# A change to a kernel

A Trainium2 kernel in raw Bass. Each change is traced through the code before it is run; then its result is given, and at the end why.

## The inputs

From the reference program:

~~~python
D_MODEL = 1024
BATCH = 1
SEQ = 512
DEPTH = 1
MIX_WIDTH = D_MODEL
ATT_WIDTH = MIX_WIDTH // 2
POOL_WIDTH = MIX_WIDTH - ATT_WIDTH
HEAD_DIM = 64
N_Q_HEADS = ATT_WIDTH // HEAD_DIM
N_KV_HEADS = 2
Q_PER_KV = N_Q_HEADS // N_KV_HEADS
KV_WIDTH = N_KV_HEADS * HEAD_DIM
Q_BLOCK = 128
GRID_W = 64
AXIS_ROPE_DIM = HEAD_DIM // 2
ROPE_THETA = 10000.0
POOL_WINDOWS = (2, 4, 8, 16)
N_POOL_GROUPS = len(POOL_WINDOWS)
POOL_GROUP_DIM = POOL_WIDTH // N_POOL_GROUPS
IN_PROJ_WIDTH = ATT_WIDTH + 2 * KV_WIDTH + POOL_WIDTH
D_FF = 2816
CONV_W = 3
N_MOD = 6
EPS = 1e-6
N_HEADS_A = 8
N_HEADS_B = 8
WIDTH_A = N_HEADS_A * HEAD_DIM
WIDTH_B = N_HEADS_B * HEAD_DIM
ROPE_DIM = HEAD_DIM // 4
ROPE_THETA_2 = 500000.0
IDX_HEADS = 8
IDX_DIM = 64
TOPK_MAX = 256
BLOCK_Q = 128
D_FF_2 = 4 * D_MODEL
IN_SPLITS = (WIDTH_A, WIDTH_A, WIDTH_A,
             WIDTH_B, WIDTH_B, WIDTH_B,
             IDX_HEADS * IDX_DIM, IDX_DIM,
             IDX_HEADS,
             D_MODEL, D_MODEL)
def setup_inputs(seed=0):
    out = dict(first_inputs(seed))
    for name, value in second_inputs(seed + 1).items():
        if name != "x":
            out[name + "_2"] = value
    return out
def setup_inputs(seed=0):
    import zlib
    import numpy as np
    out = dict(_drawn_inputs(seed))
    spreads = {}
    factors = {'b_ada': 3.509,
     'norm1_g': 7.035,
     'q_norm_g': 8.0,
     'k_norm_g': 8.0,
     'norm2_g': 5.074,
     'conv_b': 22.076,
     'b_ada_2': 17.155,
     'g_pre_mix_2': 8.0,
     'g_post_mix_2': 8.0,
     'g_pre_ffn_2': 8.0,
     'g_post_ffn_2': 8.0}
    for name, (base, spread) in spreads.items():
        noise = np.random.default_rng([zlib.crc32(name.encode()), seed]).standard_normal(out[name].shape)
        drawn = base * np.exp(spread * noise) if base else spread * noise
        out[name] = __import__('jax').numpy.asarray(drawn.astype(out[name].dtype))
    for name, factor in factors.items():
        out[name] = (out[name] * factor).astype(out[name].dtype)
    return out
~~~

## The kernel

This version passes the check below. Parts that the changes do not touch are left out, as marked.

~~~python
from contextlib import ExitStack
import numpy as np
import concourse.bass as bass
from concourse import mybir
F32 = mybir.dt.float32
F32R = mybir.dt.float32r
ALU = mybir.AluOpType
ACT = mybir.ActivationFunctionType
AX = mybir.AxisListType.X
T = 512
D = 1024
FF1 = 2816
FF2 = 4096
EPS = 1e-6
LOW = -1e38
TAKEN = -3e38
# ... lines 17 to 23 left out
    def transpose(self, *a, **k):
        return lambda e: e.transpose(*a, **k)
    def activation(self, *a, **k):
        return lambda e: e.activation(*a, **k)
    def tensor_copy(self, *a, **k):
        return lambda e: e.tensor_copy(*a, **k)
    def tensor_tensor(self, *a, **k):
        return lambda e: e.tensor_tensor(*a, **k)
    def tensor_scalar(self, *a, **k):
        return lambda e: e.tensor_scalar(*a, **k)
    def scalar_tensor_tensor(self, *a, **k):
        return lambda e: e.scalar_tensor_tensor(*a, **k)
    def tensor_reduce(self, *a, **k):
        return lambda e: e.tensor_reduce(*a, **k)
# ... lines 38 to 54 left out
class Tok:
    def __init__(self, sem, value):
        self.sem, self.value = sem, value
class Queue:
    def __init__(self, sem):
        self.sem, self.ops, self.count, self.seen = sem, [], 0, {}
    def wait(self, *toks):
        for t in toks:
            if t is not None and self.seen.get(id(t.sem), 0) < t.value:
                self.seen[id(t.sem)] = t.value
                self.ops.append(lambda e, t=t: e.wait_ge(t.sem, t.value))
    def raw(self, fn):
        self.ops.append(fn(BOUND))
    def do(self, fn, *toks):
        self.wait(*toks)
        self.count += 1
        ins = fn(BOUND)
        self.ops.append(lambda e: ins(e).then_inc(self.sem, 1))
        return self.last()
    def last(self):
# ... lines 75 to 78 left out
class Loads:
    def __init__(self, sem):
        self.sem, self.count = sem, 0
    def start(self, q, dst, src):
        self.count += 16
        q.ops.append(lambda e: e.dma_start(dst, src).then_inc(self.sem, 16))
        return Tok(self.sem, self.count)
class Buf:
    def __init__(self, ring, i):
# ... lines 88 to 100 stand in the diff
def constants():
    i = np.arange(128)
    ident = np.eye(128, dtype=np.float32)
# ... lines 104 to 124 left out
    on = (d < 16)[:, None]
# ... lines 126 to 139 left out
def program(nc, ctx, made, a, specs):
# ... lines 141 to 144 left out
    def sb(name, shape, dt=F32):
        return once(name, lambda: nc.sbuf_tensor(name, shape, dt))
    def sem(name):
        return once(name, lambda: nc.semaphore(name))
    XT = sb("XT", [128, 8, T])
    HH = sb("HH", [128, 8, T], F32R)
    HL = sb("HL", [128, 8, T], F32R)
# ... lines 152 to 154 left out
    ZR = sb("ZR", [128, 16384], F32R)
    ZF = sb("ZF", [128, 4096])
    SC = sb("SC", [128, 5120])
    CST = sb("CST", [128, 704])
    ROT = sb("ROT", [128, 2, T])
    RB = sb("RB", [128, T])
    VT = sb("VT", [128, 342])
    ONES = sb("ONES", [128, 128])
    MOD = sb("MOD", [128, 12, 8])
    CA = sb("CA", [128, 16])
    GS = sb("GS", [128, 4, 8])
    WI = sb("WI", [128, 3, 8])
# ... lines 167 to 169 left out
    IDN, BD, CAUS, STR, STN = (CST[:, 128 * i:128 * i + 128] for i in range(5))
    EDGE = CST[:, 640:704]
    banks = [once(f"B{i}", lambda i=i: nc.psum_tensor(f"B{i}", [128, 512], F32)) for i in range(8)]
    P, A, V, G, S = (Queue(sem(n)) for n in ("s_pe", "s_act", "s_dve", "s_pool", "s_sp"))
    main, sring, tring, oring = Ring(banks), Ring([]), Ring([]), Ring([])
    def slot(i, n=1):
        return SC[:, 512 * i:512 * (i + n)]
    def now():
        return [q.last() for q in (P, A, V, G)]
# ... lines 179 to 185 stand in the diff
        if tables[0] != name:
            tables[0] = name
            A.raw(lambda e: e.preload_act_table_set(name))
    def mm(out, l, r, start, stop, last=False):
        fn = lambda e: e.matmul(out, l, r, start=start, stop=stop)
        return P.do(fn) if last else P.raw(fn)
    def mm3(out, lh, ll, rh, rl, start, stop, last=False):
        mm(out, lh, rh, start, False)
        mm(out, lh, rl, False, False)
        return mm(out, ll, rh, False, stop, last)
    wload = [Loads(sem(f"s_w{i}")) for i in range(2)]
    wstate = {"n": 0, "log": [], "raw": {}, "conv": {}, "used": {}}
    def w_load(i):
        if i >= len(specs):
            return
        for t in wstate["conv"].get(i - 2, wstate.get("raw_free", ())):
            S.wait(t)
        nk, nn, segs = specs[i]
        dst = RAW[:, i % 2, 0:nk * nn].rearrange("p (k n) -> p k n", k=nk)
        for d, s in segs(dst):
            tok = wload[i % 2].start(S, d, s)
        wstate["raw"][i] = tok
    def w_split(i):
        if i >= len(specs):
            return
        n = specs[i][0] * specs[i][1]
        r, h, l = RAW[:, i % 2, 0:n], WH[:, i % 2, 0:n], WL[:, i % 2, 0:n]
        ta = A.do(lambda e: e.activation(h, r, ACT.Copy), wstate["raw"][i], wstate["used"].get(i - 2))
        tg = G.do(lambda e: e.tensor_tensor(l, r, h.bitcast(F32), ALU.subtract), ta)
        wstate["conv"][i] = (ta, tg)
    class Slab:
        pass
    def slab(nk, nn, segs):
        i = wstate["n"]
        wstate["n"] += 1
        wstate["log"].append((nk, nn, segs))
        w = Slab()
        w.i = i
        w.h = WH[:, i % 2, 0:nk * nn].rearrange("p (k n) -> p k n", k=nk)
        w.l = WL[:, i % 2, 0:nk * nn].rearrange("p (k n) -> p k n", k=nk)
        w.done = lambda t: wstate["used"].__setitem__(i, t)
        if specs:
            w_load(i + 2)
            w_split(i + 1)
            P.wait(*wstate["conv"][i])
        return w
    def plain(src, k0, nk, n0, nn=256):
        return nk, nn, lambda dst: [(dst, src[128 * k0:128 * (k0 + nk), n0:n0 + nn]
                                     .rearrange("(k p) n -> p k n", p=128))]
    def parts(src, cols):
        def segs(dst):
            at, out = 0, []
            for c0, n in cols:
                out.append((dst[:, :, at:at + n], src[:, c0:c0 + n].rearrange("(k p) n -> p k n", p=128)))
                at += n
            return out
        return 8, sum(n for _, n in cols), segs
    def feature(w, col, xh, xl, ks, ready=(), n0=0):
        b = main.take()
        P.wait(*b.free)
        P.wait(*ready)
        o = b.ap[:, 0:T - n0]
        for j, k in enumerate(ks):
            t = mm3(o, w.h[:, k, col:col + 128], w.l[:, k, col:col + 128], xh(j)[:, n0:T], xl(j)[:, n0:T],
# ... lines 250 to 255 stand in the diff
        for b in bs:
            P.wait(*b.free)
        for i, b in enumerate(bs):
            for k in range(8):
                P.wait(hi[k])
# ... lines 261 to 263 left out
        for i, b in enumerate(bs):
            for k in range(8):
                P.wait(lo[k])
# ... lines 267 to 282 stand in the diff
    t_eps = V.do(lambda e: e.memset(EPSC[:, :], EPS))
    t_vt = l_v.start(S, VT[:, :], a["vecs"])
    t_c = l_c.start(S, CST[:, :], a["consts"][:, 0:704])
# ... lines 286 to 288 left out
    use_tables("silu_and_others")
    t_ca = A.do(lambda e: e.activation(CA[:, :], VT[:, 0:16], ACT.Silu), t_vt)
    use_tables("natural_log_exp_and_others")
    cw = lambda i, ch: VT[:, (128, 172, 248)[i] + ch:(129, 173, 249)[i] + ch]
    cb = lambda ch: VT[:, 84 + ch:85 + ch]
    vec = lambda c, n=8: VT[:, c:c + n]
    early = [ZF[:, 1024 * i:1024 * i + 1024] for i in range(2)] + [slot(2 + 2 * i, 2) for i in range(4)]
    ACC = [ZF[:, 2048:3072], ZF[:, 3072:4096]]
    l_ada = [Loads(sem(f"s_ada{i}")) for i in range(6)]
    ada_order = [(j, k) for j in (1, 0, 2, 3, 4, 5, 6, 7, 8, 9, 10, 11) for k in range(8)]
    EARLY = 16
    mods, ada_bufs, ada_used, acc_free = {}, {}, {}, [None, None]
    def ada_load(n):
        if n < len(ada_order):
            j, k = ada_order[n]
            i = n % 6 if n < EARLY else n % 2
            S.wait(ada_used.get(i))
# ... lines 306 to 308 left out
    def ada_sum(j, t):
        acc = ACC[j % 2]
        for half in range(2):
            b = main.take()
            P.wait(t, t_c, *b.free)
            for i in range(4):
                tp = P.do(lambda e: e.transpose(b.ap[:, 128 * i:128 * i + 128],
# ... lines 316 to 320 left out
        bias = vec(16 + 8 * j) if j < 6 else vec(292 + 8 * (j - 6))
        mods[j] = V.do(lambda e: e.tensor_tensor(MOD[:, j, :], MOD[:, j, :], bias, ALU.add), tr, t_vt)
    def ada():
        pend, t = None, None
        for n, (j, k) in enumerate(ada_order):
            i, tok = ada_bufs.pop(n)
            src, acc = early[i], ACC[j % 2]
# ... lines 328 to 330 left out
            else:
                t = V.do(lambda e: e.scalar_tensor_tensor(out=acc, in0=src, scalar=c, in1=acc, op0=ALU.mult,
                                                          op1=ALU.add), tok, t)
            ada_used[i] = t
# ... lines 335 to 341 stand in the diff
            if pend and (k == 2 or n < EARLY):
                ada_sum(*pend)
                pend = None
# ... lines 345 to 351 left out
    def ada_steps(n):
        for _ in range(n):
            next(ada_gen, None)
    for n in range(6):
        ada_load(n)
    xt = [None] * 8
    P.wait(t_c)
    for k in range(8):
        b = main.take()
        P.wait(*b.free)
        for q in range(4):
            P.wait(t_x[q])
# ... lines 364 to 370 left out
    def root(bank, tok, inv, y, tmp, v, free_y, free_v):
# ... lines 372 to 374 left out
        t3 = V.do(lambda e: e.tensor_scalar(v, bank, inv, EPS, ALU.mult, ALU.add), t1, *free_v)
        t4 = V.do(lambda e: e.tensor_tensor(tmp, y, y, ALU.mult), t2)
        t5 = V.do(lambda e: e.scalar_tensor_tensor(out=tmp, in0=tmp, scalar=-0.5, in1=v, op0=ALU.mult, op1=ALU.mult),
# ... lines 378 to 388 stand in the diff
                self.tok = A.do(lambda e: e.activation(self.acc, ap, ACT.Square), tok, *self.start)
                self.free = self.start
            else:
# ... lines 392 to 397 left out
            if k == 7:
                b = self.b = main.take()
                P.wait(self.tok, *b.free)
                mm(b.ap[:, :], ONES[:, :], self.acc, True, False)
                P.wait(self.last)
# ... lines 403 to 408 stand in the diff
            self.b.done(tb)
            return t
    def gains(row, gcol, sc, tok):
        return V.do(lambda e: e.scalar_tensor_tensor(out=GS[:, row, :], in0=MOD[:, sc, :], scalar=1.0, in1=vec(gcol),
                                                     op0=ALU.add, op1=ALU.mult), tok, t_vt)
    def modulate(nrm, sh, t_rb, tok):
        free = now()
        V.wait(t_rb)
        prods, his, los = [], [], []
        for k in range(8):
            prods.append(V.do(lambda e: e.tensor_tensor(slot(k), slot(k), RB[:, :], ALU.mult), nrm.xg[k]))
            his.append(A.do(lambda e: e.activation(HH[:, k, :], slot(k), ACT.Identity, bias=MOD[:, sh, k:k + 1]),
                            prods[k], tok, *free))
        for k in range(8):
            los.append(V.do(lambda e: e.scalar_tensor_tensor(out=HL[:, k, :], in0=slot(k), scalar=MOD[:, sh, k:k + 1],
                                                             in1=HH[:, k, :].bitcast(F32), op0=ALU.add,
                                                             op1=ALU.subtract), his[k], *free))
        return his, los
    def split(t_ap, hi, lo, tok, *free):
        th = A.do(lambda e: e.activation(hi, t_ap, ACT.Copy), tok, *free)
        tl = G.do(lambda e: e.tensor_tensor(lo, t_ap, hi.bitcast(F32), ALU.subtract), th, *free)
        return th, tl
    def split_bank(bank, hi, lo, tok, *free, scale=1.0):
        th = A.do(lambda e: e.activation(hi, bank, ACT.Copy, scale=scale), tok, *free)
        if scale == 1.0:
            tl = V.do(lambda e: e.tensor_tensor(lo, bank, hi.bitcast(F32), ALU.subtract), th, *free)
        else:
            tl = V.do(lambda e: e.scalar_tensor_tensor(out=lo, in0=bank, scalar=scale, in1=hi.bitcast(F32),
                                                       op0=ALU.mult, op1=ALU.subtract), th, *free)
        return th, tl
    def rope(src, mask, hi, lo, t1, t2, toks, free, n0=0):
        cos, sin = ROT[:, 0, n0:T], ROT[:, 1, n0:T]
        ta = V.do(lambda e: e.stream_shuffle(t1, src, mask), *toks)
        tb = V.do(lambda e: e.tensor_tensor(t2, src, cos, ALU.mult), t_rot)
        tc = G.do(lambda e: e.tensor_tensor(t1, t1, sin, ALU.mult), ta, t_rot)
# ... lines 444 to 464 stand in the diff
                active.remove(g)
    KH, KL = ZR[:, 0:512], ZR[:, 512:1024]
    VH, VL = ZR[:, 1024:1536], ZR[:, 1536:2048]
# ... lines 468 to 470 left out
    w_in = a["w_in"][0]
    class Part:
        pass
    def q_slab(c):
        def segs(dst):
            out = []
            for half in range(2):
                src = w_in[:, 256 * half + 64 * c:256 * half + 64 * c + 128].rearrange("(k p) n -> p k n", p=128)
                for j in range(2):
                    out.append((dst[:, :, 128 * j + 64 * half:128 * j + 64 * half + 64], src[:, :, 64 * j:64 * j + 64]))
            return out
        return 8, 256, segs
    w = slab(*q_slab(0))
    bq = feature2(w, h_ready)
    base = now()
    qksets = Ring([(slot(0), slot(1), slot(2)), (slot(6), slot(7), slot(8))], *base)
    def qk_norm(bk, gcol, hi, lo, res):
        st = qksets.take()
# ... lines 489 to 494 left out
        P.wait(t, *b2.free)
# ... lines 496 to 502 left out
        _, res.tok = rope(s3, SWAP16, hi, lo, s1, s2, (tu,), base)
        st.done(*res.tok)
    qs = {}
    kpart = Part()
    def start_q(c, bk):
        q = qs[c] = Part()
        q.ap = ZR[:, 2048 + 1024 * c:3072 + 1024 * c]
        active.append(qk_norm(bk, 340, q.ap[:, 0:512], q.ap[:, 512:1024], q))
# ... lines 511 to 529 stand in the diff
    def turn(p, tok, pt, b, nblk):
        tb = tring.take()
        P.wait(tok, *tb.free)
# ... lines 533 to 544 left out
    def weigh(pt, vh, vl, toks, causal):
        o = oring.take()
        P.wait(*toks, *o.free)
# ... lines 548 to 552 left out
        o.tok = t
        return o
    cur = {}
    def back(p, tok, c, half, blk, nblk, vh, vl, vtok, causal, out):
        if blk == 0:
            cur["pt"], cur["toks"] = ptring.take(), []
        pt, toks = cur["pt"], cur["toks"]
        tb = turn(p, tok, pt, blk, nblk)
        yield
        toks += turned(tb, pt)
        if blk == 3:
# ... lines 564 to 583 stand in the diff
        th = A.do(lambda e: e.activation(MAH[r, c, :], o.ap[r, :], ACT.Copy), o.tok, *base)
        yield
        tl = V.do(lambda e: e.tensor_tensor(MAL[r, c, :], o.ap[r, :], MAH[r, c, :].bitcast(F32), ALU.subtract), th, *base)
        o.done(tl)
        mix_toks.extend((th, tl))
    def unit1(c, half, blk):
        q = qs[c]
        r = slice(64 * half, 64 * half + 64)
        sbk = sring.take()
        P.wait(*q.tok, *kpart.tok, *sbk.free)
# ... lines 594 to 596 left out
        st = stat.take()
# ... lines 598 to 601 left out
        t = A.do(lambda e: e.activation(p.ap, sbk.ap[:, :], ACT.Exp, bias=st.ap[:, 1:2], scale=0.125,
                                        accum_out=st.ap[:, 2:3]), t, *p.free)
        sbk.done(t)
        yield
        t = V.do(lambda e: e.reciprocal(st.ap[:, 3:4], st.ap[:, 2:3]), t)
        t = V.do(lambda e: e.tensor_scalar(p.ap, p.ap, st.ap[:, 3:4], None, ALU.mult), t)
        st.done(t)
# ... lines 609 to 640 stand in the diff
        this, other, w = PB, PC, 2
        while w < (2, 4, 8, 16)[g]:
            q = w // 2
# ... lines 644 to 655 left out
        pooled[g] = (m, t)
    def pool_out(g):
        m, tm = pooled[g]
        wb = wpool.take()
        S.wait(*wb.free)
        tw = l_wp[g % 3].start(S, wb.ap, a["w_pool"][0, g])
        b = main.take()
        P.wait(tm, tw, *b.free)
        t = mm(b.ap[:, :], wb.ap, m, True, True, True)
# ... lines 665 to 676 stand in the diff
        def segs(dst):
            out = [(dst[64 * i:64 * i + 64, 0:4, :],
                    src[256 * i:256 * i + 256, n0:n0 + 256].rearrange("(c r) n -> r c n", r=64)) for i in range(2)]
# ... lines 680 to 683 left out
    while 4 not in mods:
        ada_steps(1)
    nrm = Norm(0, gains(0, 72, 4, mods[4]))
# ... lines 687 to 714 left out
        s.tok = t
# ... lines 716 to 726 left out
    def up1(c0, n):
        h = hid.take()
        h.toks, h.n = [], n
        for p in range(0, n, 2):
            gates = []
            w = slab(*plain(w_up, 0, 8, 128 * (c0 + p)))
            for i, bk in enumerate(both(w, c0 + p == 0)):
# ... lines 734 to 740 stand in the diff
                s = conv(bk, 22 + c0 + p + i)
                g = gates[i]
                t = V.do(lambda e: e.tensor_tensor(s.ap, s.ap, g.ap, ALU.mult), s.tok, g.tok)
                g.done(t)
                k = p + i
                t = split(s.ap, h.ap[:, 512 * k:512 * k + 512], h.ap[:, 4096 + 512 * k:4608 + 512 * k], t, *h.free)
# ... lines 747 to 753 stand in the diff
            w = slab(*plain(src, c0, h.n, 256 * p))
            for i in range(2):
# ... lines 756 to 762 left out
        while 5 not in mods:
# ... lines 764 to 774 left out
    nrm = Norm(0, gains(0, 128 + 88, 7, mods[7]))
# ... lines 776 to 781 left out
    S.wait(*now())
    t_rot = l_rot.start(S, ROT[:, :, :], a["consts"][:, 704 + 2 * T:704 + 4 * T].rearrange("p (a n) -> p a n", a=2))
    h_ready = modulate(nrm, 6, t_rb, mods[6])
    base = now()
    w_in2 = a["w_in_2"][0]
    OBH = ZR[:, 0:2048].rearrange("p (c n) -> p c n", c=4)
    OBL = ZR[:, 2048:4096].rearrange("p (c n) -> p c n", c=4)
    KIH, KIL = ZR[:, 4096:4608], ZR[:, 4608:5120]
    qkring = Ring([ZR[:, 5120 + 2048 * i:7168 + 2048 * i] for i in range(2)], *base)
    VP = ZR[:, 9216:11264]
    ptring = Ring([ZR[:, 11264:15360]], *base)
# ... lines 793 to 820 stand in the diff
            t = split_bank(bk.ap[:, :], hi, lo, bk.tok, *q.free, scale=scale)
# ... lines 822 to 834 stand in the diff
            tb, t = rope(bk.ap[:, :], SWAP8, q.ap[:, 1024 * i:1024 * i + 512], q.ap[:, 1024 * i + 512:1024 * i + 1024],
                         *st.ap, (bk.tok, *st.free), q.free)
            bk.done(tb)
# ... lines 838 to 844 stand in the diff
    bki, bwi = feature2(w, h_ready)
    st = rsets.take()
    tb, t_ki = rope(bki.ap[:, :], SWAP8, KIH, KIL, *st.ap, (bki.tok, *st.free), base)
    bki.done(tb)
    st.done(*t_ki)
# ... lines 850 to 914 stand in the diff
            v = MSK[:, o:o + 128 * blk]
            t1 = V.do(lambda e: e.tensor_scalar(v, v, IDX_SCALE, None, ALU.mult), t_isc[blk])
# ... lines 917 to 921 left out
        for _ in range(TOPK // 8):
            for blk in (1, 2, 3):
                v = MSK[:, moff[blk]:moff[blk] + 128 * (blk + 1)]
                t = V.do(lambda e: e.max(M8[:, blk - 1, :], v), t_isc[blk])
                t_isc[blk] = V.do(lambda e: e.match_replace(v, M8[:, blk - 1, :], v, TAKEN), t)
# ... lines 927 to 949 stand in the diff
    vh = lambda c: lambda j: VP[:, 1024 * (c % 2) + 128 * j:1024 * (c % 2) + 128 * j + 128]
# ... lines 951 to 974 stand in the diff
        yield from back(r, t, c, half, blk, blk + 1, vh(c), vl(c), lambda: vtoks["b", c], True, outb)
    def outb(o, c, half):
# ... lines 977 to 986 left out
    def outa(o, c, half):
# ... lines 988 to 991 left out
        o.done(t)
        oa_toks.append(t)
# ... lines 994 to 1026 stand in the diff
    OAH = ZR[:, 4096:6144].rearrange("p (c n) -> p c n", c=4)
    OAL = ZR[:, 6144:8192].rearrange("p (c n) -> p c n", c=4)
    MGH = ZR[:, 8192:12288].rearrange("p (c n) -> p c n", c=8)
# ... lines 1030 to 1064 left out
    Y = ZF[:, :].rearrange("p (c n) -> p c n", c=8)
# ... lines 1066 to 1068 left out
    nrm = Norm()
    yt = [None] * 8
    for p in range(4):
        w = slab(*plain(a["w_out_2"][0], 0, 8, 256 * p))
        for i in range(2):
# ... lines 1074 to 1076 left out
                w.done(bk.tok)
            nrm.add(bk.ap[:, :], bk.tok)
            yt[m] = A.do(lambda e: e.activation(Y[:, m, :], bk.ap[:, :], ACT.Copy, scale=GS[:, 1, m:m + 1]),
# ... lines 1080 to 1097 stand in the diff
    hid = Ring([ZR[:, 8192 * i:8192 * i + 8192] for i in range(2)], *now())
    fr = Ring([slot(i) for i in range(6)], *now())
    def up2(c0):
        h = hid.take()
        h.toks, h.n = [], 8
# ... lines 1103 to 1131 left out
    nrm = Norm()
# ... lines 1133 to 1143 left out
    for half in range(2):
        for q in range(4):
            n = 4 * half + q
            b = main.take()
            P.wait(*b.free)
            for k in range(4):
                P.wait(xo[4 * half + k])
# ... lines 1151 to 1159 left out
            S.wait(t)
            outs[n % 4] = l_o[n % 4].start(S, a["out"][0, 128 * q:128 * q + 128, 512 * half:512 * half + 512], s.ap)
            s.done(outs[n % 4])
    S.wait(*outs.values())
# ... lines 1164 to 1167 left out
        _, specs = program(nc, ctx, made, a, [])
        (P, A, V, G, S), _ = program(nc, ctx, made, a, specs)
# ... lines 1170 to 1189 left out
def kernel(**inputs):
# ... lines 1191 to 1195 left out
    arrays, args = {}, {}
# ... lines 1197 to 1199 left out
        args[name] = nc.dram_tensor(f"in_{name}", arr.shape, _mybir.dt.from_np(arr.dtype), kind="ExternalInput").ap()
    arrays["in_vecs"] = vectors({n: _np.asarray(inputs[n]) for n in _VECS})
    args["vecs"] = nc.dram_tensor("in_vecs", arrays["in_vecs"].shape, _mybir.dt.float32, kind="ExternalInput").ap()
    arrays["in_consts"] = constants()
    args["consts"] = nc.dram_tensor("in_consts", arrays["in_consts"].shape, _mybir.dt.float32, kind="ExternalInput").ap()
# ... lines 1205 to 1208 left out
~~~

## The check

Each version is built for the chip and then run in the instruction-level simulator with its race detector on. The run must end, and the outputs must be finite and agree with the reference within bounds. A version can fail by a data race, a semaphore race, a deadlock, NaN or inf, wrong values, a read of memory that it has not written, or a refusal by the build. The simulator fills memory that was never written with NaN and refuses most reads of bytes that still belong to an earlier tile.

## Change 1, to the kernel above

~~~diff
--- before.py
+++ after.py
@@ -88,13 +88,14 @@
         self.ring, self.i, self.ap, self.free = ring, i, ring.aps[i], ring.toks[i]
     def done(self, *toks):
         self.ring.toks[self.i] = toks
+        self.ring.idle.append(self.i)
 class Ring:
     def __init__(self, aps, *toks):
-        self.aps, self.toks, self.n = aps, [toks] * len(aps), 0
+        self.refill(aps, toks)
+    def refill(self, aps, toks):
+        self.aps, self.toks, self.idle = aps, [toks] * len(aps), list(range(len(aps)))
     def take(self):
-        i = self.n % len(self.aps)
-        self.n += 1
-        assert self.toks[i] is not None, "taken before its last use is written down"
+        i = self.idle.pop(0)
         b = Buf(self, i)
         self.toks[i] = None
         return b
@@ -179,7 +180,7 @@
     def deal(n_main, n_s=0, n_t=0, n_o=0):
         at, t = 0, now()
         for ring, n in ((main, n_main), (sring, n_s), (tring, n_t), (oring, n_o)):
-            ring.aps, ring.toks, ring.n = banks[at:at + n], [t] * n, 0
+            ring.refill(banks[at:at + n], t)
             at += n
     tables = [None]
     def use_tables(name):
@@ -250,6 +251,27 @@
                     j == 0, j == len(ks) - 1, j == len(ks) - 1)
         b.tok = t
         return b
+    def pieces_feature(w, col, n0=0):
+        b = main.take()
+        P.wait(*b.free)
+        o = b.ap[:, 0:T - n0]
+        for k in range(8):
+            b.tok = mm3(o, w.h[:, k, col:col + 128], w.l[:, k, col:col + 128], HH[:, k, n0:T], HL[:, k, n0:T],
+                        k == 0, k == 7, k == 7)
+            if k % 2 and k < 7:
+                yield
+        return b
+    def pieces_tokens(w, col):
+        b = main.take()
+        P.wait(*b.free)
+        for q in range(4):
+            for k in range(8):
+                b.tok = mm3(b.ap[:, 128 * q:128 * q + 128], HH[:, k, 128 * q:128 * q + 128],
+                            HL[:, k, 128 * q:128 * q + 128], w.h[:, k, col:col + 128], w.l[:, k, col:col + 128],
+                            k == 0, k == 7, q == 3 and k == 7)
+            if q < 3:
+                yield
+        return b
     def feature2(w, ready, n0=(0, 0)):
         hi, lo = ready
         bs = [main.take(), main.take()]
@@ -267,16 +289,6 @@
                 b.tok = mm(b.ap[:, :], w.h[:, k, 128 * i:128 * i + 128], HL[:, k, :], False, k == 7, k == 7)
         w.done(b.tok)
         return bs
-    def tokens(w, col):
-        b = main.take()
-        P.wait(*b.free)
-        for q in range(4):
-            for k in range(8):
-                t = mm3(b.ap[:, 128 * q:128 * q + 128], HH[:, k, 128 * q:128 * q + 128],
-                        HL[:, k, 128 * q:128 * q + 128], w.h[:, k, col:col + 128], w.l[:, k, col:col + 128],
-                        k == 0, k == 7, q == 3 and k == 7)
-        b.tok = t
-        return b
     hx = (lambda k: HH[:, k, :]), (lambda k: HL[:, k, :])
     l_c, l_v, l_rot = (Loads(sem(n)) for n in ("s_cst", "s_vec", "s_rot"))
     t_ones = V.do(lambda e: e.memset(ONES[:, :], 1.0))
@@ -335,7 +347,11 @@
             if n < EARLY:
                 if n + 6 < EARLY:
                     ada_load(n + 6)
-                elif n in (14, 15):
+                if specs and n == 5:
+                    w_load(0)
+                if specs and n == 9:
+                    w_load(1)
+                if n >= 14:
                     ada_load(n + 2)
             else:
                 ada_load(n + 2)
@@ -378,11 +394,23 @@
                   t3, t4)
         return t3, V.do(lambda e: e.scalar_tensor_tensor(out=y, in0=tmp, scalar=1.5, in1=y, op0=ALU.add, op1=ALU.mult), t5)
     class Norm:
-        def __init__(self, row=None, tok=None):
-            self.acc, self.sq, self.n, self.start = slot(8), slot(9), 0, now()
+        def __init__(self, row=None, tok=None, by_pe=False):
+            self.acc, self.sq, self.n, self.start, self.by_pe = slot(8), slot(9), 0, now(), by_pe
             self.row, self.xg, self.gtok = row, [None] * 8, tok
             use_tables("natural_log_exp_and_others")
+        def add_pe(self, ap, tok):
+            k = self.n
+            self.n += 1
+            if k == 0:
+                self.b, self.ring = main.take(), Ring([self.acc, self.sq], *self.start)
+                P.wait(*self.b.free)
+            q = self.ring.take()
+            P.wait(A.do(lambda e: e.activation(q.ap, ap, ACT.Square), tok, *q.free))
+            self.mm = mm(self.b.ap[:, :], ONES[:, :], q.ap, k == 0, k == 7, True)
+            q.done(self.mm)
         def add(self, ap, tok):
+            if self.by_pe:
+                return self.add_pe(ap, tok)
             k = self.n
             self.n += 1
             if k == 0:
@@ -403,6 +431,9 @@
                 self.mm = mm(b.ap[:, :], ONES[:, :], self.sq, False, True, True)
         def gain(self, k, tok):
             self.xg[k] = A.do(lambda e: e.activation(slot(k), XT[:, k, :], ACT.Copy, scale=GS[:, self.row, k:k + 1]),
+                              tok, self.gtok, *self.start)
+        def gain_v(self, k, tok):
+            self.xg[k] = V.do(lambda e: e.tensor_scalar(slot(k), XT[:, k, :], GS[:, self.row, k:k + 1], None, ALU.mult),
                               tok, self.gtok, *self.start)
         def finish(self):
             tb, t = root(self.b.ap[:, :], self.mm, 1.0 / D, RB[:, :], self.acc, self.sq, self.start, ())
@@ -444,21 +475,24 @@
         td = V.do(lambda e: e.tensor_tensor(t2, t2, t1, ALU.add), tb, tc)
         th, tl = split(t2, hi, lo, td, *free)
         return tb, (th, tl)
-    if specs:
-        w_load(0)
-        w_load(1)
-        w_split(0)
-    l_rot_now = l_rot.start(S, ROT[:, :, :], a["consts"][:, 704:704 + 2 * T].rearrange("p (a n) -> p a n", a=2))
-    t_rot = l_rot_now
-    ada_steps(16)
-    nrm = Norm(0, gains(0, 64, 1, mods[1]))
+    nrm = Norm(0)
     for k in range(8):
         nrm.add(XT[:, k, :], xt[k])
     t_rb = nrm.finish()
+    ada_steps(9)
+    nrm.gtok = gains(0, 64, 1, mods[1])
     for k in range(8):
         nrm.gain(k, xt[k])
+    t_rot = l_rot.start(S, ROT[:, :, :], a["consts"][:, 704:704 + 2 * T].rearrange("p (a n) -> p a n", a=2))
+    ada_steps(7)
+    if specs:
+        w_split(0)
     h_ready = modulate(nrm, 0, t_rb, mods[0])
     active = []
+    tick = [0]
+    def run_all(g):
+        for n, _ in enumerate(g):
+            assert n < 1000, "never ends"
     def step():
         for g in list(active):
             if next(g, "end") == "end":
@@ -511,19 +545,20 @@
     start_q(0, bq[0])
     start_q(1, bq[1])
     step()
-    w = slab(*parts(w_in, [(512, 256)]))
-    bk = feature(w, 0, *hx, range(8))
-    step()
-    ada_steps(2)
-    step()
-    active.append(qk_norm(bk, 341, KH, KL, kpart))
-    step()
-    bk = tokens(w, 128)
-    w.done(bk.tok)
-    t_v2 = split_bank(bk.ap[:, :], VH, VL, bk.tok, *base)
-    bk.done(*t_v2)
-    step()
-    step()
+    def kv_part():
+        w = slab(*parts(w_in, [(512, 256)]))
+        bk = yield from pieces_feature(w, 0)
+        active.append(qk_norm(bk, 341, KH, KL, kpart))
+        yield
+        bk = yield from pieces_tokens(w, 128)
+        w.done(bk.tok)
+        t = split_bank(bk.ap[:, :], VH, VL, bk.tok, *base)
+        bk.done(*t)
+        t_v2.extend(t)
+    t_v2 = []
+    for _ in kv_part():
+        step()
+    ada_steps(1)
     deal(2, 3, 2, 1)
     pring = Ring([slot(3), slot(4), slot(5)], *base)
     stat = Ring([ST[:, 4 * i:4 * i + 4] for i in range(8)])
@@ -564,20 +599,30 @@
             o = weigh(pt, vh, vl, toks + list(vtok()), causal)
             yield
             yield from out(o, c, half)
-    def attend(pairs, unit, fills, each):
-        n = 0
-        units = [(c, half, blk) for c in range(pairs) for half in range(2) for blk in range(4)]
-        while n < len(units) or active:
-            if n < len(units):
-                g = unit(*units[n])
-                next(g)
+    def attend(units, make, need, filler, rate, each):
+        for u in units:
+            while not need(*u):
+                next(filler)
+                step()
+            g = make(*u)
+            next(g)
             each()
-            if n in fills:
-                fills[n]()
+            for _ in range(rate):
+                next(filler, None)
             step()
-            if n < len(units):
-                active.append(g)
-            n += 1
+            active.append(g)
+        while active:
+            each()
+            for _ in range(rate):
+                next(filler, None)
+            step()
+        for _ in filler:
+            step()
+            assert active or tick[0] < 10000, "never ends"
+            tick[0] += 1
+        while active:
+            step()
+    all_units = [(c, half, blk) for c in range(4) for half in range(2) for blk in range(4)]
     mix_toks = []
     def out1(o, c, half):
         r = slice(64 * half, 64 * half + 64)
@@ -609,32 +654,17 @@
         yield
         yield from back(p, t, c, half, blk, 4, lambda j: VH[:, 128 * j:128 * j + 128],
                         lambda j: VL[:, 128 * j:128 * j + 128], lambda: t_v2, False, out1)
-    wq = [None]
-    def fill_q(c):
-        if c % 2 == 0:
-            wq[0] = slab(*q_slab(c))
-        bk = feature(wq[0], 128 * (c % 2), *hx, range(8))
-        if c % 2:
-            wq[0].done(bk.tok)
-        start_q(c, bk)
     PA, PB, PC = (SC[:, 3072 + 544 * i:3616 + 544 * i] for i in range(3))
     wpool = Ring([SC[:, 4704 + 128 * i:4832 + 128 * i] for i in range(3)], *base)
     l_wp = [Loads(sem(f"s_wp{i}")) for i in range(3)]
     pooled = {}
-    def pool_group(g):
-        if g % 2 == 0:
-            wq[0] = slab(*parts(w_in, [(768 + 128 * g, 256)]))
-        bk = feature(wq[0], 128 * (g % 2), *hx, range(8))
-        if g % 2:
-            wq[0].done(bk.tok)
-        pooled["read"] = bk.tok
-        active.append(pool_mean(g, bk))
     def pool_mean(g, bk):
-        if g == 0:
+        if not pooled:
             qkfree = [x for ts in qksets.toks for x in ts]
             pooled["free"] = tuple(V.do(lambda e: e.memset(z, 0.0), *qkfree) for z in (PA[:, 0:16], PA[:, 528:544]))
         t = A.do(lambda e: e.activation(PA[:, 16:528], bk.ap[:, :], ACT.Copy), bk.tok, *pooled["free"])
         bk.done(t)
+        pooled["free"] = None
         yield
         lo, hi = 1, 544
         t = V.do(lambda e: e.tensor_tensor(PB[:, lo:hi], PA[:, lo - 1:hi - 1], PA[:, lo:hi], ALU.add), t)
@@ -665,12 +695,37 @@
         wb.done(t)
         t = A.do(lambda e: e.activation(m, b.ap[:, :], ACT.Copy, scale=VT[:, 80 + g:81 + g]), t, t_vt)
         b.done(t)
-        mix_toks.extend(split(m, HH[:, g, :], HL[:, g, :], t, pooled["read"]))
-        yield
-    fills = {1: lambda: fill_q(2), 4: lambda: fill_q(3), 12: lambda: pool_group(0), 16: lambda: pool_group(1),
-             20: lambda: pool_group(2), 24: lambda: pool_group(3)}
-    fills.update({28 + 2 * g: lambda g=g: active.append(pool_out(g)) for g in range(4)})
-    attend(4, unit1, fills, lambda: ada_steps(1))
+        mix_toks.extend(split(m, HH[:, g, :], HL[:, g, :], t, pooled_read[0]))
+        yield
+    def fill1():
+        w = slab(*q_slab(2))
+        for c in (2, 3):
+            bk = yield from pieces_feature(w, 128 * (c % 2))
+            start_q(c, bk)
+            yield
+        w.done(bk.tok)
+        while len(qksets.idle) < 2:
+            yield
+        for g in range(4):
+            if g % 2 == 0:
+                w = slab(*parts(w_in, [(768 + 128 * g, 256)]))
+            bk = yield from pieces_feature(w, 128 * (g % 2))
+            if g % 2:
+                w.done(bk.tok)
+            pooled_read[0] = bk.tok
+            active.append(pool_mean(g, bk))
+            while g not in pooled:
+                yield
+        for g in range(4):
+            run_all(pool_out(g))
+            yield
+    pooled_read = [None]
+    def ada_tick():
+        tick[0] += 1
+        if tick[0] % 4:
+            ada_steps(1)
+    attend(all_units, unit1, lambda c, half, blk: c in qs and "tok" in qs[c].__dict__ and "tok" in kpart.__dict__,
+           fill1(), 1, ada_tick)
     deal(8)
     def out_slab(n0):
         src = a["w_out"][0]
@@ -734,7 +789,7 @@
                 s = conv(bk, c0 + p + i)
                 s.tok = A.do(lambda e: e.activation(s.ap, s.ap, ACT.Silu), s.tok)
                 gates.append(s)
-            ada_steps(1)
+            ada_steps(2)
             w = slab(*plain(w_up, 0, 8, FF1 + 128 * (c0 + p)))
             for i in range(2):
                 bk = feature(w, 128 * i, *hx, range(8))
@@ -747,7 +802,7 @@
                 s.done(*t)
                 h.toks += t
             w.done(bk.tok)
-            ada_steps(1)
+            ada_steps(2)
         return h
     def down(h, src, c0, each):
         for p in range(4):
@@ -793,28 +848,35 @@
     OA = ZF[:, 0:2048].rearrange("p (c n) -> p c n", c=4)
     MSK = ZF[:, 2048:3200]
     moff = [None, 0, 256, 640]
+    IDR, CAR, SNR = (ZR[:, 15872 + 128 * i:16000 + 128 * i] for i in range(3))
+    MKR = [CAR, ZR[:, 4096:4352], ZR[:, 4352:4736], ZR[:, 15360:15872]]
+    t_masks = [A.do(lambda e: e.activation(d, s, ACT.Copy), *base) for d, s in ((IDR, IDN), (CAR, CAUS), (SNR, STN))]
     vtoks = {}
     vfree = {0: base, 1: base}
     qk = {}
     def v_slab(col, key, c):
         w = slab(*parts(w_in2, [(col + 128 * c, 256)]))
         for i in range(2):
-            bk = tokens(w, 128 * i)
+            bk = yield from pieces_tokens(w, 128 * i)
             if i:
                 w.done(bk.tok)
+            while vfree[i] is None:
+                yield
             hi, lo = VP[:, 1024 * i:1024 * i + 512], VP[:, 1024 * i + 512:1024 * i + 1024]
             th = A.do(lambda e: e.activation(hi, bk.ap[:, :], ACT.Copy), bk.tok, *vfree[i])
             tl = V.do(lambda e: e.tensor_tensor(lo, bk.ap[:, :], hi.bitcast(F32), ALU.subtract), th)
             bk.done(tl)
             vtoks[key, c + i] = (th, tl)
-            yield
+            vfree[i] = None
             yield
     def b_pair(c):
         w = slab(*parts(w_in2, [(1536 + 128 * c, 128), (2048 + 128 * c, 128)]))
-        q = qk["b", c] = qkring.take()
+        while not qkring.idle:
+            yield
+        q = qkring.take()
         q.tok = []
         for i, scale in enumerate((0.125, 1.0)):
-            bk = feature(w, 128 * i, *hx, range(8))
+            bk = yield from pieces_feature(w, 128 * i)
             if i:
                 w.done(bk.tok)
             hi, lo = q.ap[:, 1024 * i:1024 * i + 512], q.ap[:, 1024 * i + 512:1024 * i + 1024]
@@ -822,13 +884,15 @@
             bk.done(*t)
             q.tok += t
             yield
-            yield
+        qk["b", c] = q
     def a_pair(c):
         w = slab(*parts(w_in2, [(128 * c, 128), (512 + 128 * c, 128)]))
-        q = qk["a", c] = qkring.take()
+        while not qkring.idle:
+            yield
+        q = qkring.take()
         q.tok = []
         for i in range(2):
-            bk = feature(w, 128 * i, *hx, range(8))
+            bk = yield from pieces_feature(w, 128 * i)
             if i:
                 w.done(bk.tok)
             st = rsets.take()
@@ -838,7 +902,7 @@
             st.done(*t)
             q.tok += t
             yield
-            yield
+        qk["a", c] = q
     rsets = Ring([(slot(4), slot(5)), (slot(8), slot(9))], *base)
     rr = Ring([slot(0), slot(1), slot(2), slot(3)], *base)
     w = slab(*parts(w_in2, [(3584, 64), (3584, 64), (3648, 128)]))
@@ -850,65 +914,68 @@
     s = rr.take()
     t = A.do(lambda e: e.activation(s.ap, bwi.ap[:, :], ACT.Copy), bwi.tok, *s.free)
     bwi.done(t)
-    deal(3, 4, 1, 0)
-    def qi_part(c):
-        if c % 2 == 0:
-            qi_part.w = slab(*parts(w_in2, [(3072 + 128 * c, 256)]))
-        bk = feature(qi_part.w, 128 * (c % 2), *hx, range(8), (), 128)
-        if c % 2:
-            qi_part.w.done(bk.tok)
+    deal(4, 4)
+    def qi_part(w, c):
+        bk = yield from pieces_feature(w, 128 * (c % 2), 128)
+        while not qkring.idle:
+            yield
         q = qkring.take()
         st = rsets.take()
         s1, s2 = st.ap
         tb, q.tok = rope(bk.ap[:, 0:384], SWAP8, q.ap[:, 0:384], q.ap[:, 512:896], s1[:, 0:384], s2[:, 0:384],
                          (bk.tok, *st.free), q.free, 128)
+        q.bank_tok = bk.tok
         bk.done(tb)
         st.done(*q.tok)
-        return q
-    qi = {0: qi_part(0)}
-    b = main.take()
-    P.wait(t, *b.free)
-    for i in range(3):
-        t = P.do(lambda e: e.transpose(b.ap[:, 128 * i:128 * i + 128], s.ap[:, 128 * i + 128:128 * i + 256], IDN))
-    s.done(t)
-    t_wi = V.do(lambda e: e.tensor_copy(WI[:, :, :], b.ap[:, 0:384].rearrange("p (i n) -> p i n", i=3)[:, :, 0:8]), t)
-    b.done(t_wi)
-    qi[1] = qi_part(1)
+        qi[c] = q
+        yield
+    def fill_index():
+        w = slab(*parts(w_in2, [(3072, 256)]))
+        yield from qi_part(w, 0)
+        b = main.take()
+        P.wait(t, *b.free)
+        for i in range(3):
+            tp = P.do(lambda e: e.transpose(b.ap[:, 128 * i:128 * i + 128], s.ap[:, 128 * i + 128:128 * i + 256], IDN))
+        s.done(tp)
+        wi_tok.append(V.do(lambda e: e.tensor_copy(
+            WI[:, :, :], b.ap[:, 0:384].rearrange("p (i n) -> p i n", i=3)[:, :, 0:8]), tp))
+        b.done(wi_tok[0])
+        yield from qi_part(w, 1)
+        w.done(qi[1].bank_tok)
+        yield from v_slab(2560, "b", 0)
+        w = slab(*parts(w_in2, [(3328, 256)]))
+        yield from qi_part(w, 2)
+        yield from qi_part(w, 3)
+        w.done(qi[3].bank_tok)
+        yield from b_pair(0)
+    qi, wi_tok = {}, []
     t_isc = [None] * 4
-    def index_scores(c, half, blk):
+    def index_unit(c, half, blk):
         q, o, n = qi[c], 64 * half, 128 * (blk + 1)
         sbk = sring.take()
         P.wait(*q.tok, *t_ki, *sbk.free)
         t = mm3(sbk.ap[:, 0:n], q.ap[o:o + 64, 128 * blk - 128:128 * blk],
                 q.ap[o:o + 64, 384 + 128 * blk:512 + 128 * blk], KIH[o:o + 64, 0:n], KIL[o:o + 64, 0:n],
                 True, True, True)
+        if half == 1 and blk == 3:
+            q.done(t)
+            ki_read[0] = t
         s = rr.take()
         ta = A.do(lambda e: e.activation(s.ap[:, 0:n], sbk.ap[:, 0:n], ACT.Relu), t, *s.free)
         sbk.done(ta)
+        yield
         out = MSK[:, moff[blk]:moff[blk] + n]
         wcol = WI[:, blk - 1, 2 * c + half:2 * c + half + 1]
         if c == 0 and half == 0:
-            tv = V.do(lambda e: e.tensor_scalar(out, s.ap[:, 0:n], wcol, None, ALU.mult), ta, t_wi, *base)
+            tv = V.do(lambda e: e.tensor_scalar(out, s.ap[:, 0:n], wcol, None, ALU.mult), ta, *wi_tok, *base)
         else:
             tv = V.do(lambda e: e.scalar_tensor_tensor(out=out, in0=s.ap[:, 0:n], scalar=wcol, in1=out,
                                                        op0=ALU.mult, op1=ALU.add), ta, t_isc[blk])
         s.done(tv)
         t_isc[blk] = tv
-        return t
-    def between(c):
-        if c == 0:
-            return list(v_slab(2560, "b", 0))
-        if c in (1, 2):
-            qi[c + 1] = qi_part(c + 1)
-        else:
-            active.append(b_pair(0))
-            step()
-    for c in range(4):
-        for half in range(2):
-            for blk in (1, 2, 3):
-                t = index_scores(c, half, blk)
-        qi[c].done(t)
-        between(c)
+    ki_read = [None]
+    attend([(c, half, blk) for c in range(4) for half in range(2) for blk in (1, 2, 3)], index_unit,
+           lambda c, half, blk: c in qi and wi_tok, fill_index(), 2, lambda: None)
     def choose():
         for blk in (1, 2, 3):
             o = moff[blk]
@@ -927,23 +994,23 @@
                 yield
         for blk in (1, 2, 3):
             v = MSK[:, moff[blk]:moff[blk] + 128 * (blk + 1)]
-            t_isc[blk] = V.do(lambda e: e.tensor_scalar(v, v, TAKEN, LOW, ALU.not_equal, ALU.mult), t_isc[blk])
+            t_isc[blk] = V.do(lambda e: e.tensor_scalar(MKR[blk], v, TAKEN, LOW, ALU.not_equal, ALU.mult), t_isc[blk],
+                              *t_ki, ki_read[0])
             yield
     choose_gen = choose()
-    def scores(q, half, blk):
+    def scores(q, half, blk, mask, *toks):
         n, o = 128 * (blk + 1), 64 * half
+        at = n - mask.shape[1]
         sbk = sring.take()
-        P.wait(*q.tok, *sbk.free)
+        P.wait(*q.tok, *sbk.free, *t_masks, *toks)
         sbk.tok = mm3(sbk.ap[:, 0:n], q.ap[o:o + 64, 128 * blk:128 * blk + 128],
                       q.ap[o:o + 64, 512 + 128 * blk:640 + 128 * blk], q.ap[o:o + 64, 1024:1024 + n],
-                      q.ap[o:o + 64, 1536:1536 + n], True, True, True)
+                      q.ap[o:o + 64, 1536:1536 + n], True, False)
+        sbk.tok = mm(sbk.ap[:, at:n], IDR, mask, False, True, True)
         if half == 1 and blk == 3:
             q.done(sbk.tok)
         return sbk
-    step()
-    step()
-    step()
-    deal(2, 3, 2, 1)
+    deal(3, 2, 2, 1)
     base3 = now()
     xr = Ring([slot(0), slot(1)], *base3)
     yr = Ring([slot(2), slot(3), slot(6), slot(7)], *base3)
@@ -951,24 +1018,21 @@
     vl = lambda c: lambda j: VP[:, 1024 * (c % 2) + 512 + 128 * j:1024 * (c % 2) + 640 + 128 * j]
     def unitb(c, half, blk):
         n = 128 * (blk + 1)
-        sbk = scores(qk["b", c], half, blk)
+        sbk = scores(qk["b", c], half, blk, SNR)
         z = sbk.ap[:, 0:n]
         s = xr.take()
         l = s.ap[:, 0:n]
-        dl = s.ap[:, 128 * blk:n]
         t = A.do(lambda e: e.activation(l, z, ACT.Abs), sbk.tok, *s.free)
         t = A.do(lambda e: e.activation(l, l, ACT.Exp, scale=-1.0), t)
         t = A.do(lambda e: e.activation(l, l, ACT.Ln, bias=ONES[:, 0:1]), t, t_ones)
         yield
         r = yr.take()
-        x, dx = r.ap[:, 0:n], r.ap[:, 128 * blk:n]
+        x = r.ap[:, 0:n]
         t = V.do(lambda e: e.scalar_tensor_tensor(out=l, in0=z, scalar=0.0, in1=l, op0=ALU.max, op1=ALU.add), t)
-        t = V.do(lambda e: e.tensor_tensor(dl, dl, STR, ALU.mult), t)
         t = V.do(lambda e: e.tensor_tensor_scan(x[:, ::-1], l[:, ::-1], l[:, ::-1], 0.0, ALU.add, ALU.max), t, *r.free)
         s.done(t)
         t = V.do(lambda e: e.tensor_tensor(x, z, x, ALU.subtract), t)
         sbk.done(t)
-        t = V.do(lambda e: e.tensor_tensor(dx, dx, STN, ALU.add), t)
         yield
         t = A.do(lambda e: e.activation(x, x, ACT.Exp), t)
         yield
@@ -994,33 +1058,33 @@
         yield
     def unita(c, half, blk):
         n = 128 * (blk + 1)
-        sbk = scores(qk["a", c], half, blk)
-        m = CAUS if blk == 0 else MSK[:, moff[blk]:moff[blk] + n]
+        sbk = scores(qk["a", c], half, blk, MKR[blk], t_isc[blk])
         yield
         p, st = xr.take(), stat.take()
         x = p.ap[:, 0:n]
-        t = V.do(lambda e: e.scalar_tensor_tensor(out=x, in0=sbk.ap[:, 0:n], scalar=0.125, in1=m, op0=ALU.mult,
-                                                  op1=ALU.add), sbk.tok, t_isc[blk], *p.free)
+        t = V.do(lambda e: e.tensor_reduce(st.ap[:, 0:1], sbk.ap[:, 0:n], AX, ALU.max), sbk.tok, *st.free)
+        t = V.do(lambda e: e.tensor_scalar(st.ap[:, 1:2], st.ap[:, 0:1], -0.125, None, ALU.mult), t)
+        yield
+        t = A.do(lambda e: e.activation(x, sbk.ap[:, 0:n], ACT.Exp, bias=st.ap[:, 1:2], scale=0.125,
+                                        accum_out=st.ap[:, 2:3]), t, *p.free)
         sbk.done(t)
-        t = V.do(lambda e: e.tensor_reduce(st.ap[:, 0:1], x, AX, ALU.max), t, *st.free)
-        t = V.do(lambda e: e.tensor_scalar(st.ap[:, 1:2], st.ap[:, 0:1], -1.0, None, ALU.mult), t)
-        yield
-        t = A.do(lambda e: e.activation(x, x, ACT.Exp, bias=st.ap[:, 1:2], accum_out=st.ap[:, 2:3]), t)
         yield
         t = V.do(lambda e: e.reciprocal(st.ap[:, 3:4], st.ap[:, 2:3]), t)
         t = V.do(lambda e: e.tensor_scalar(x, x, st.ap[:, 3:4], None, ALU.mult), t)
         st.done(t)
         yield
         yield from back(p, t, c, half, blk, blk + 1, vh(c), vl(c), lambda: vtoks["a", c], True, outa)
-    go = lambda f, *args: lambda: active.append(f(*args))
-    fb = {1: go(b_pair, 1), 9: go(b_pair, 2), 17: go(b_pair, 3), 22: go(v_slab, 2560, "b", 2), 27: go(a_pair, 0)}
-    attend(4, unitb, fb, lambda: [next(choose_gen, None) for _ in range(2)])
-    for _ in choose_gen:
-        pass
-    list(v_slab(1024, "a", 0))
+    def chain(*gens):
+        for g in gens:
+            yield from g
+    have = lambda key: lambda c, half, blk: (key, c) in qk and (blk < 3 or (key, c) in vtoks)
+    attend(all_units, unitb, have("b"), chain(b_pair(1), v_slab(2560, "b", 2), b_pair(2), b_pair(3), a_pair(0)), 2,
+           lambda: [next(choose_gen, None) for _ in range(2)])
+    run_all(choose_gen)
+    deal(2, 3, 2, 1)
+    run_all(v_slab(1024, "a", 0))
     xr = Ring([slot(0), slot(1), slot(2), slot(3), slot(6), slot(7)], *now())
-    fa = {1: go(a_pair, 1), 9: go(a_pair, 2), 17: go(a_pair, 3), 22: go(v_slab, 1024, "a", 2)}
-    attend(4, unita, fa, lambda: None)
+    attend(all_units, unita, have("a"), chain(a_pair(1), v_slab(1024, "a", 2), a_pair(2), a_pair(3)), 1, lambda: None)
     deal(8)
     use_tables("sigmoid_and_others")
     base = now()
@@ -1080,18 +1144,19 @@
                          bk.tok, tc, *nrm.start)
             bk.done(yt[m])
     def post(t_rb, yt, nrm=None):
-        out = []
-        for m in range(8):
+        out = [None] * 8
+        order = (2, 0, 1, 5, 3, 4, 7, 6)
+        for m in order:
             q = G if m in (2, 5, 7) else V
             t = q.do(lambda e: e.tensor_tensor(Y[:, m, :], Y[:, m, :], RB[:, :], ALU.mult), t_rb, yt[m])
-            t = q.do(lambda e: e.tensor_tensor(XT[:, m, :], XT[:, m, :], Y[:, m, :], ALU.add), t)
-            out.append(t)
-            if nrm is not None:
-                nrm.add(XT[:, m, :], t)
-                nrm.gain(m, t)
+            out[m] = q.do(lambda e: e.tensor_tensor(XT[:, m, :], XT[:, m, :], Y[:, m, :], ALU.add), t)
+        if nrm is not None:
+            for m in (0, 1, 2, 3, 4, 5, 6, 7):
+                nrm.add(XT[:, m, :], out[m])
+                nrm.gain_v(m, out[m])
         return out
     t_rb = nrm.finish()
-    nrm = Norm(2, gains(2, 128 + 104, 10, mods[10]))
+    nrm = Norm(2, gains(2, 128 + 104, 10, mods[10]), True)
     post(t_rb, yt, nrm)
     t_rb = nrm.finish()
     h_ready = modulate(nrm, 9, t_rb, mods[9])
~~~

### Trace

1. Hunks in order.
- `Ring` replaces its counter with an `idle` list, `done` appends the index, and `deal` calls `refill`.
- `pieces_feature` and `pieces_tokens` hold one `main` bank across yields; `tokens` goes.
- `ada` issues `w_load(0)` and `w_load(1)` at n = 5 and 9.
- `Norm` gains `add_pe` and `gain_v`.
- The opening part moves `Norm(0)`, eight `add` calls and `finish` ahead of `ada_steps(9)`, then the gains, then `ada_steps(7)`.
- `kv_part`, `attend` and `fill1` reschedule the first attention. `pool_mean` and `pool_out` change their free tokens.
- The MLP takes more `ada_steps`.
- `IDR`, `CAR`, `SNR` and `MKR` use `ZR` columns 4096 to 4736 and 15360 to 16256. Masks are added by a matmul.
- The index part becomes `index_unit`, with new deals and fills.
- `post` reorders its work and feeds a PE-summed norm.

2. `Ring`. With eight banks, `idle` starts as 0 to 7; the first `take` pops 0, and `done` puts 0 back with its tokens. An empty list raises at build time. A `done` arriving after a `refill` would put an index in twice, if the refilled ring still has that index. At the first `deal(2, 3, 2, 1)`, the old code gave the k `qk_norm` three steps after it was appended. Now `kv_part` yields once after the append and three times in `pieces_tokens`, which makes four steps. That transition is no tighter than before. Inside the attention only two `main` banks exist, and one is held by `pieces_feature` over four pieces. The span for which `qk_norm` holds `b2` lies in left-out lines, so the possibility of an empty ring stays open.

3. The opening part: which bytes do the early `ada` buffers hold when `Norm(0)` starts? `early = [ZF[:, 1024 * i:1024 * i + 1024] for i in range(2)] + [slot(2 + 2 * i, 2) for i in range(4)]`. Thus early[0] and early[1] are in `ZF`, early[2] is slots 2-3, early[3] slots 4-5, early[4] slots 6-7 and early[5] slots 8-9. `slot(8, 2)` is `SC[:, 4096:5120]`.

4. `for n in range(6): ada_load(n)` runs before the transposes of x. For n = 5, i = 5, so the load belongs to early[5]. The exact `start` call is in left-out lines, but `ada` reads `src, acc = early[i], ACC[j % 2]` under the load's token, so that is where the loaded data must be. The consumer of n = 5 is the sixth `ada` step.

5. `nrm = Norm(0)` now comes before every `ada` step. It sets `self.acc, self.sq ... = slot(8), slot(9)` and `self.start = now()`. `now()` returns tokens of P, A, V and G only; it holds no load semaphore. The first `add` emits `A.do(lambda e: e.activation(self.acc, ap, ACT.Square), tok, *self.start)`, where `tok` is `xt[0]`. This writes `SC[:, 4096:4608]`, the first half of early[5].

6. Could another wait order the DMA for n = 5 before that Square? `xt[k]` follows from the x loads and `t_c`, which carry other semaphores than `s_ada5`. The DMA page of the Trainium skill says that completion is not FIFO per issuing engine, and that only the full count of a DMA's semaphore means that all its data landed. Neither an x load's count nor a place in S's queue supplies that. The only printed consumer of the `s_ada5` token is V's instruction for n = 5, and it now sits after the norm. The DMA write and the ScalarE write of slot 8 are unordered. Slot 9 (`self.sq`) has the same exposure, and `finish` also passes both slots to `root` as scratch.

7. Was this pair closed in the version before? There, `ada_steps(16)` preceded `Norm`, so V had waited on and consumed all sixteen early loads. Loads from n = 16 on use `i = n % 6 if n < EARLY else n % 2`, which confines them to `ZF`. `now()` then covered the last V reads. The removed `ada_steps(16)` carried exactly the missing ordering.

8. The gains. After `ada_steps(9)`, n = 0 to 8 have been handled, and loads up to n = 14 are issued. Pending n = 9, 10, 11 use i = 3, 4, 5, meaning slots 4-5, 6-7, 8-9; n = 12, 13 use `ZF`; n = 14 uses slots 2-3. `nrm.gain` writes `slot(k)` for k = 0 to 7 waiting on `tok, self.gtok, *self.start`. At k = 4 it overwrites early[3], whose n = 9 data V reads only in the following `ada_steps(7)`. Nothing makes that V read and the A write of slot 4 ordered, since n = 9 waits on its own load and on V's chain. n = 15 will even load slots 4-5 again after `ada_used[3]`, on top of the gained x. `gtok` covers V up to the gains calculation, not these later reads or loads. This is a second, independent set of conflicts, with wrong modulation values as a consequence.

9. `w_load` at n = 5 and 9 is ahead of `w_split(0)`, which needs `wstate["raw"][0]`. It exists after six steps. This closes.

10. `pool_mean`: `pooled["free"] = None` would break a second mean starting early, but `while g not in pooled: yield` delays each one until the previous finishes. The unseen tail must set `free` again. `pool_out` writes `HH[:, g, :]` after `pooled_read[0]`, the last projection's token, so P's reads are complete.

11. Masks. `MKR[1]` and `MKR[2]` overlap `KIH` and `KIL` at 4096 to 4736. The choose write waits `*t_ki, ki_read[0]`, where the last unit c = 3, half 1, blk 3 supplies P's final read, so it is ordered. `MKR[3]` at 15360 starts where `ptring` ends. `IDR` with a mask of `[128, n]` gives legal equal-row F32R operands in SBUF. `IDR.T @ mask` returns the mask, added without `start`, so the written bits make it accumulate. In `unitb` a hugely negative z gives softplus 0 and exp 0, matching the removed `STR` multiply if both masks are strict; the constants themselves are left out.

12. `add_pe` uses a two-slot ring, waits A's Square on P, and returns each slot with its matmul token. `gain_v` reads the same XT after `out[m]`. Both are ordered.

13. Weighing: the bank shortage of step 2 rests on unseen lines. Steps 5 and 8 rest on printed buffer expressions and printed waits, and occur in the opening of the kernel on any schedule. The wrong modulation would follow, but the race detector should meet the unordered accesses to slots 8 and 4 first. The forecast is a data race between an early `ada` load (or its V reader) and the norm's ScalarE writes.

Verdict before the run: it fails with a data race (chance of passing: 4 in 100).

### Result

The version failed with a data race.

~~~text
RaceCondition: Single-core race (core 0)
WRITE(SC) without proper synchronization with prior op WRITE(SC) that updates s_ada5 to 16, but this WRITE only waited on s_ada5 >= 0. The prior op is SDMA packets on HWDGE queue of SP (qSPDynamicHW) engines 0,1,2,3,4,5,6,7,8,9,10,11,12,13,14,15 (#11 on engine 0).
Prior Instruction I-12446 :  SP DMACopy out=[dt.float32@SC_set+4096:[[5120, 128], [1, 1024]]] in=[dt.float32@in_w_ada_set+3933184:[[6144, 128], [1, 1024]]] queue=qSPDynamicHW mode=Copy oob_is_err=True cce_op=AluOpType.bypass single_packet=False ant_dge_precooked=True  update:S[s_ada5]+=16
Current Instruction I-7644 : ACT Activation wait:S[s_dve]>=6 out=[dt.float32@SC_set+4096:[[5120, 128], [1, 512]]] in=[dt.float32@XT_set:[[4096, 128], [1, 512]], 0, 1, 0] func=ActivationFunctionType.Square  update:S[s_act]++1
~~~

## Trying a fix

Steps 5 and 6 found it. I-12446 is the load of `early[5]`, slots 8-9 at SC+4096, raising `s_ada5` to 16; I-7644 is the norm's first Square into `slot(8)`, its wait being `s_dve` >= 6. The repair must separate the norm's scratch from pending loads and hold the slot 2-7 gains until all early buffers are read.

~~~diff
--- before.py
+++ after.py
@@ -477,4 +477,5 @@
         return tb, (th, tl)
     nrm = Norm(0)
+    nrm.acc, nrm.sq = slot(0), slot(1)
     for k in range(8):
         nrm.add(XT[:, k, :], xt[k])
@@ -482,8 +483,9 @@
     ada_steps(9)
     nrm.gtok = gains(0, 64, 1, mods[1])
+    t_rot = l_rot.start(S, ROT[:, :, :], a["consts"][:, 704:704 + 2 * T].rearrange("p (a n) -> p a n", a=2))
+    ada_steps(7)
+    nrm.start = now()
     for k in range(8):
         nrm.gain(k, xt[k])
-    t_rot = l_rot.start(S, ROT[:, :, :], a["consts"][:, 704:704 + 2 * T].rearrange("p (a n) -> p a n", a=2))
-    ada_steps(7)
     if specs:
         w_split(0)
~~~

Slots 0 and 1 belong to no early buffer, so the norm can still precede `ada_steps(9)`. The new `nrm.start` covers V's reads of all sixteen early loads and the norm's own use of slots 0 and 1; loads from n = 16 on stay in `ZF`. The risks are a left-out use of slots 0 and 1, and faults hidden so far: an empty `main` ring in the first attention, or the reused `ZR` columns of the masks. Chance of passing: 58 in 100.

The patched version passed the check.

The pass confirms that the first norm can precede `ada_steps(9)` with its scratch in slots 0 and 1; the patched version was not run on a chip. This cures the fault. The gain loop gives up its place before `ada_steps(7)`, though slots 0 and 1 needed no such delay. No run tested the scratch move or the later gains alone. Moving the buffers in the `early` list is another place to mend slots 8 and 9.

## Why change 1 failed

By the DMA page of the Trainium skill, a DMA's data counts as landed only at its semaphore's full increment. Before the change, `ada_steps(16)` made V wait for and consume every early load, and `now()` then passed that order on through V's count. The change puts `Norm(0)` and its `add` calls before all of those V instructions, so no token that the first Square waits on covers load 5.

A chip is exposed too: the DMA may overwrite the squares, or the Square may spoil the weights V reads. Not run.

The trace in hindsight. The forecast was right. Steps 3 to 6 decided it, and they hold. Step 8's second fault, gains over slots still used by loads 9, 10, 14 and 15 (load 11 is in slots 8-9, which the gains do not write), holds by the code but no run names it; the patched version closes it, since its gain loop comes after `ada_steps(7)` with fresh tokens. The doubts of step 2 (bank shortage), step 10 (`free` being set again) and step 11 (strict masks) rested on left-out lines. The pass of the patched version, which keeps those parts, shows that they do not fail the check.

To carry over. When a block that waits on prefetch loads is moved after another that uses scratch, compare each prefetch buffer's columns with that scratch, and check that the new first writer waits for the instruction that consumed the load, which itself waited on the load's own semaphore, or that the load is issued only after the last use of the scratch. A compute-queue token taken before the consuming instruction does not cover that load's reader and, as here, may not cover the load.
